# A change to a kernel

A Trainium2 kernel in raw Bass. Each change is traced through the code before it is run; then its result is given, and at the end why.

## The inputs

From the reference program:

~~~python
D_MODEL = 1024
BATCH = 1
SEQ = 256
DEPTH = 2
CTX_LEN = 256
GRID_W = 64
N_EVEN = (DEPTH + 1) // 2
N_ODD = DEPTH // 2
EPS = 1e-6
MLA_HEADS = 8
QK_NOPE = 64
QK_ROPE = 32
QK_HEAD = QK_NOPE + QK_ROPE
V_HEAD = 64
Q_LORA = 256
KV_LORA = 128
MLA_WIDTH = MLA_HEADS * V_HEAD
ROPE_BASE = 10000.0
ATTN_BLOCK = 128
S5_WIDTH = 512
S5_GROUP = 16
S5_GROUPS = S5_WIDTH // S5_GROUP
S5_STATE = 64
S5_MIN_STEP = 1e-3
S5_MAX_STEP = 1e-1
EVEN_IN = Q_LORA + KV_LORA + QK_ROPE + S5_WIDTH
EVEN_OUT = MLA_WIDTH + S5_WIDTH
HY_WIDTH = D_MODEL
FILT_EMB = 33
FILT_BANDS = (FILT_EMB - 1) // 2
FILT_HIDDEN = 64
SHORT_CONV = 3
HY_MIN_DECAY = -math.log(1e-2) / 1.5
HY_MAX_DECAY = -math.log(1e-2) / 0.3
N_EXPERTS = 64
TOP_K = 6
EXPERT_FF = 256
SHARED_FF = 256
ROUTE_SCALE = 2.5
MOE_BLOCK = 256
kernel_name = 'hybrid_mla_s5_hyena_moe_prefix_dit'
~~~

The reference program's inputs, by name, type and shape:

~~~text
x: float32 [1, 256, 1024]
c: float32 [1, 1024]
ctx: float32 [1, 256, 1024]
c_ctx: float32 [1024]
ada_w: float32 [2, 1024, 6144]
ada_b: float32 [2, 6144]
ev_w_in: float32 [1, 1024, 928]
mla_q_norm: float32 [1, 256]
mla_w_uq: float32 [1, 256, 768]
mla_kv_norm: float32 [1, 128]
mla_w_ukv: float32 [1, 128, 1024]
mla_q_qknorm: float32 [1, 96]
mla_k_qknorm: float32 [1, 96]
s5_lam_re: float32 [1, 2, 32, 64]
s5_lam_im: float32 [1, 2, 32, 64]
s5_log_step: float32 [1, 2, 32]
s5_b_re: float32 [1, 2, 32, 64, 16]
s5_b_im: float32 [1, 2, 32, 64, 16]
s5_c_re: float32 [1, 2, 32, 16, 64]
s5_c_im: float32 [1, 2, 32, 16, 64]
s5_d: float32 [1, 512]
s5_glu_w: float32 [1, 512, 512]
s5_glu_b: float32 [1, 512]
ev_w_out: float32 [1, 1024, 1024]
hy_w_in: float32 [1, 1024, 3072]
hy_conv_w: float32 [1, 3, 3072]
hy_conv_b: float32 [1, 3072]
hy_f_w1: float32 [1, 33, 64]
hy_f_b1: float32 [1, 64]
hy_f_w2: float32 [1, 64, 64]
hy_f_b2: float32 [1, 64]
hy_f_w3: float32 [1, 64, 2048]
hy_f_freq: float32 [1, 64]
hy_bias: float32 [1, 1024]
hy_w_out: float32 [1, 1024, 1024]
moe_router_w: float32 [2, 1024, 64]
moe_router_b: float32 [2, 64]
moe_w_gate: float32 [2, 64, 1024, 256]
moe_w_up: float32 [2, 64, 1024, 256]
moe_w_down: float32 [2, 64, 256, 1024]
moe_sh_gate: float32 [2, 1024, 256]
moe_sh_up: float32 [2, 1024, 256]
moe_sh_down: float32 [2, 256, 1024]
~~~

## The kernel

This version passes the check below. Parts that the changes do not touch are left out, as marked.

~~~python
import math
from contextlib import ExitStack
import numpy as np
import concourse.bass as bass
from concourse import mybir
F32 = mybir.dt.float32
U32 = mybir.dt.uint32
BF16 = mybir.dt.bfloat16
ALU = mybir.AluOpType
ACT = mybir.ActivationFunctionType
AX = mybir.AxisListType
P = 128
D = 1024
KD = D // P
L = 256
# ... lines 16 to 21 left out
NCH = 2 * L // T5
# ... lines 23 to 33 left out
S = 64
# ... lines 35 to 38 left out
SG = 8
# ... lines 40 to 44 left out
WEXP = KD * FF * 2 + (FF // P) * D
# ... lines 46 to 53 left out
    out, at = {}, 0
# ... lines 55 to 66 left out
class Chain:
    def __init__(self, eng, semaphore, sem):
        self.eng, self.own, self.sem, self.n, self.counts = eng, semaphore, sem, 0, {}
    def __call__(self, ins):
        self.n += 1
        ins.then_inc(self.own, 1)
        self.eng.wait_ge(self.own, self.n)
    def then(self, ins, name):
        self.counts[name] = self.counts.get(name, 0) + 1
        ins.then_inc(self.sem(name), 1)
        self.eng.wait_ge(self.sem(name), self.counts[name])
def program(nc, A):
    with ExitStack() as ctx:
        sems = {}
        def sem(name):
            if name not in sems:
                sems[name] = ctx.enter_context(nc.semaphore(name))
            return sems[name]
        NAR = 53120
        ar = ctx.enter_context(nc.sbuf_tensor("arena", [P, NAR], F32))
        ps = ctx.enter_context(nc.psum_tensor("ps", [P, 8, 512], F32))
# ... lines 88 to 96 left out
        def at(a, width, rows=P):
            return ar[0:rows, a:a + width]
        r_cst, r_cols, r_x, r_h = region(NCST), region(NCOLS), region(KD * L), region(2 * KD * L)
        r_mod, r_ones, r_row, r_sc = region(192), region(P), region(1024), region(16)
        r_eps, r_st, r_flag, r_pad = region(1), region(34), region(2), region(3)
        r_free = top[0]
        ident = at(r_cst, P)
        ones = at(r_ones, P)
# ... lines 105 to 111 left out
        xT = tiles(r_x, KD, L)
        hT = tiles(r_h, KD, 2 * L)
        hX = tiles(r_h, KD, L)
        sqX = tiles(r_h + KD * L, KD, L)
# ... lines 116 to 120 left out
        rsx = at(r_row, 512)
# ... lines 122 to 203 left out
        rtb = m1 + 4 * WEXP
        rw = tiles(rtb + 24 * NE, KD, NE)
        NR = 4
        rparts = at(rtb + 16 * NE, NE * NR).bitcast(BF16).rearrange("p (t e c) -> p t e c", t=2, c=NR)
# ... lines 208 to 219 left out
        def acc(k):
            return ps[:, ACC + k // 2, (k % 2) * L:(k % 2 + 1) * L]
# ... lines 222 to 237 left out
        HR, HS = tiles(ff0 + 10240, 2, HYW), tiles(ff0 + 12288, 2, HYW)
# ... lines 239 to 243 left out
        hsc = ff0 + 17024
        hns = at(hsc + 1024, 8)
        YR, YS = tiles(ff0 + 6144, 2, HYW), tiles(ff0 + 8192, 2, HYW)
        ytmp = tiles(ff0 + 4096, 2, HYW)
        assert hsc + 1040 <= NAR, hsc
# ... lines 249 to 252 left out
        def scol(li, j, k, m=0):
            return mod[:, li, j, k, m:m + 1]
# ... lines 255 to 288 left out
        def _(sp):
            def load(dst, src, name, n=16):
                sp.dma_start(dst, src).then_inc(sem(name), 16)
            def ada_load(i):
                for half in range(2):
                    if i == FIRST:
                        sp.wait_ge(sem("kk_mm"), 2)
                    elif half == 0:
                        sp.wait_ge(sem("ada_used"), i - FIRST)
                    else:
                        sp.wait_ge(sem("ada_mm"), i)
                    load(ada_half[:, half], A["ada_w"][i][:, 4 * half:4 * half + 4], f"ada_in{half}")
            load(at(r_cols, NCOLS), A["cols"], "small_in")
            load(at(r_cst, NCST), A["cst"], "small_in")
            load(xT, A["xT"], "x_in")
            load(at(rh, NS5P), A["s5p"], "s5p_in")
            load(cx, A["ctxT"], "ctx_in")
            for i in range(FIRST):
                load(ada_first[i], A["ada_w"][i], f"ada_c{i}")
            load(w_in[:, :, 0:UOFF], A["w_in"][:, :, 0:UOFF], "win_in")
            load(w_in[:, :, UOFF:], A["w_in"][:, :, UOFF:], "uw_in")
            load(w_uq, A["w_uq"], "uw_in")
            load(w_ukv, A["w_ukv"], "uw_in")
            sp.wait_ge(sem("u_evicted"), 4)
            load(scr["u_scr"].rearrange("(i p) t c -> p i (t c)", p=P), u_sb.rearrange("p i t c -> p i (t c)"), "uscr_out")
            sp.wait_ge(sem("uscr_out"), 16)
            sp.wait_ge(sem("ctab_ready"), 1)
            for t in range(T5):
                load(U[t * C5:(t + 1) * C5], scr["u_scr"][:, t].rearrange("(g p) c -> p g c", p=C5), "U_in")
            ada_load(4)
            sp.wait_ge(sem("kk_ready"), 1)
            for q in range(4):
                load(scr["k_scr"].rearrange("r (i q) n -> r i q n", q=4)[:, :, q], kk[32 * q:32 * q + 32].rearrange("p i j c -> p i (j c)"), "kscr_out")
            ada_load(5)
            ada_load(6)
            sp.wait_ge(sem("kscr_out"), 64)
            sp.wait_ge(sem("bt_turned"), 16)
            for t in range(T5):
                for g2 in range(2):
                    load(toep[t * C5:(t + 1) * C5].rearrange("p (g b) m -> p g b m", b=2)[:, :, g2],
                         scr["k_scr"][g2 * C5:(g2 + 1) * C5, :, (T5 - 1 - t) * C5:(2 * T5 - 1 - t) * C5], "toep_in")
            for i in range(7, OUT_AT + 3):
                ada_load(i)
            sp.wait_ge(sem("pv_mm"), HEADS)
            load(w_out, A["ev_w_out"], "wout_in")
            load(glu_w, A["glu_w"], "glu_in")
# ... lines 335 to 341 stand in the diff
                load(wring[:, 5], A["w_shared"][li], "w_shared")
                for e in range(4):
                    load(wring[:, e], A["w_experts"][li, e], f"w_slot{e}")
                sp.wait_ge(sem("hrow_ready"), 4 * (li + 1))
                load(scr["h_scr"].rearrange("(t p) n -> p t n", p=P), xg[:, 0:2], "hscr_out")
                sp.wait_ge(sem("idx_ready"), 2 * li + 2)
                load(wring[:, 4], A["w_experts"][li, 4], "w_slot4")
                sp.wait_ge(sem("sh_down"), li + 1)
                load(wring[:, 5], A["w_experts"][li, 5], "w_slot5")
                for e in range(RING, NE):
                    sp.wait_ge(sem("dn_mm"), li * NP + (e - RING) // 2 + 1)
                    load(wring[:, slot_of(e)], A["w_experts"][li, e], f"w_slot{slot_of(e)}")
                sp.wait_ge(sem("dn_mm"), (li + 1) * NP)
                def more(s, i):
                    sp.wait_ge(sem(f"ov_d{li}"), i * OVD + OVD * NE * (s - 1) + 1)
# ... lines 357 to 363 stand in the diff
                load(hyw[:, i % 3], A["hy_w_in"][i], f"hyw_in{i % 3}")
                if i == 0:
                    load(at(hc0, NHCST), A["hcst"], "fw_in")
                    load(f_w1, A["f_w1"], "fw_in")
                    load(f_w2, A["f_w2"], "fw_in")
                    load(f_w3, A["f_w3"], "fw_in")
# ... lines 370 to 378 stand in the diff
            ch.then(pool.memset(ones, 1.0), "ones_ready")
            ch(pool.memset(st[:, 0], 0.0))
            lam8 = pw[:, :, 8]
            A8, B8 = tiles(tmp5, 2, NT5), tiles(tmp5 + 64, 2, NT5)
            t1, t2 = tiles(tmp5 + 128, 2, NT5), tiles(tmp5 + 192, 2, NT5)
            pool.wait_ge(sem("kvl_evicted"), 2)
            pool.wait_ge(sem("proj_mm"), 7)
            ch.then(pool.tensor_copy(kh[NOPE:QKH], krl[NOPE:QKH].unsqueeze(1).broadcast_to([ROPE, HEADS, 2 * L])), "kr_copied")
            pool.wait_ge(sem("lam8_ready"), 1)
            pool.wait_ge(sem("est_ready"), 8)
            for k in range(NCH):
                a = k % 2 if k < NCH // 2 else 2 + k - NCH // 2
                b = (k + 1) % 2 if k + 1 < NCH // 2 else 2 + k + 1 - NCH // 2
                ins = pool.tensor_tensor(t1, A8, st[:, a], ALU.mult)
                ch(ins)
# ... lines 394 to 398 left out
            def moe_pool(li):
# ... lines 400 to 402 left out
                def stand(name, count):
                    pool.wait_ge(sem(name), count)
                    ch.then(pool.tensor_tensor(pads, ones[:, 0:1], ones[:, 0:1], ALU.add), "stood")
# ... lines 406 to 413 left out
                def more(s, i):
                    pool.wait_ge(sem(f"ov_d{li}"), i * OVD + OVD * NE * (s - 1) + OV_INDEX)
                    pool.wait_ge(sem(f"ov_t{li}"), i + NE * (s - 1) + 1)
                    pool.tensor_tensor(ov_pad, ones[:, 0:1], ones[:, 0:1], ALU.add).then_inc(sem(f"ov_t{li}"), 1)
                    gather(xg[0:S, 0], ib[:, 0:1], f"ov_q{li}")
                pool.memset(ov_pad, 0.0).then_inc(sem(f"ov_t{li}"), 1)
                overflow(li, pool, more)
            pads, ov_pad = at(r_pad, 1), at(r_pad + 1, 1)
            moe_pool(0)
            moe_pool(1)
        @block.tensor
        def _(pe):
            def mm(out, lhsT, rhs, start, stop, skip=False):
                return pe.matmul(out, lhsT, rhs, start=start, stop=stop, skip_group_check=skip)
            def sum_squares(src, bank, n):
# ... lines 429 to 434 stand in the diff
                    pe.wait_ge(sem("ctab_ready"), 1)
                else:
                    pe.wait_ge(sem("kh_evicted"), HEADS)
                for i in range(2):
                    for d in range(2):
                        j0 = 0 if d == 0 else 1
                        off = (2 * i + d) * TW
                        for b, tab in ((bdr, ctr), (bdi, ctn)):
                            for q in range(4):
                                g = 8 * half + 4 * i + q
                                last = mm(ps[32 * q:32 * q + 32, bank, off:off + TW], b[:, 2 * g + d],
# ... lines 446 to 465 left out
            pe.wait_ge(sem("squared"), 2)
            sum_squares(hT, 0, 512).then_inc(sem("norm_mm"), 1)
# ... lines 468 to 478 left out
            for bank, c0, m in ((0, QL, P), (1, QL + KVL - NOPE, QKH)):
                for k in range(KD):
                    if bank == 0:
                        pe.wait_ge(sem("h_ctx"), k + 1)
                        pe.wait_ge(sem("h_x"), k + 1)
                    last = mm(ps[0:m, bank, :], w_in[:, k, c0:c0 + m], hT[:, k], k == 0, k == KD - 1)
# ... lines 485 to 496 left out
            pe.wait_ge(sem("squared"), 3)
            for i in range(2):
                last = mm(ps[:, 7, 0:L], ones, sql[:, 0, i * L:(i + 1) * L], i == 0, i == 1)
            last.then_inc(sem("norm_mm"), 1)
            pe.wait_ge(sem("squared"), 4)
            mm(ps[:, 1, :], ones, sql[:, 1], True, True).then_inc(sem("norm_mm"), 1)
# ... lines 503 to 566 left out
            def over_features(o, h, a, n):
                return mm(o, ident[0:HEADS, h:h + 1].broadcast_to([HEADS, QKH]), rkq[:, a:a + n], True, True)
# ... lines 569 to 684 left out
                last.then_inc(sem("mix_mm"), 1)
            def moe_pe(li):
                def turn(out, in_, one, first):
                    return mm(out, in_, one, True, True) if first else pe.transpose(out, in_, one)
                def gate_up_half(n, k0):
                    for k in range(k0, k0 + 4):
                        for g in range(2):
                            rows = slice(g * S, (g + 1) * S)
                            last = mm(ps[rows, GU, :], xgT[:, n % 2, k, rows], gate_up(slot_of(2 * n + g), k), k == 0, k == KD - 1)
                    return last
                def turn_rows(n):
                    pe.wait_ge(sem(f"gath{n % GD}"), 16 * (li * len(range(n % GD, NP, GD)) + n // GD + 1))
                    for k in range(KD):
                        last = turn(ps[:, DN + k // 4, (k % 4) * P:(k % 4 + 1) * P], xg[:, n % GD, k * P:(k + 1) * P], ident, k == 0)
                    last.then_inc(sem("tx_mm"), 1)
                def to_tokens(n, ks):
                    for k in ks:
# ... lines 702 to 713 stand in the diff
                    for c in range(2):
                        for k in range(4):
                            last = pe.transpose(ps[:, 2 * t + c, k * P:(k + 1) * P], hX[:, 4 * c + k, t * P:(t + 1) * P], ident)
                        last.then_inc(sem("hrow_mm"), 1)
                pe.wait_ge(sem("w_shared"), 16 * (li + 1))
                def shared_gate_up(c):
                    for k in range(KD):
                        last = mm(ps[:, 6 + c // 2, (c % 2) * L:(c % 2 + 1) * L], gate_up(5, k)[:, c * P:(c + 1) * P], hX[:, k], k == 0, k == KD - 1)
                    return last
                def find_tokens(q):
                    pe.wait_ge(sem("sel_ready"), li * (NE // SG) + q + 1)
# ... lines 725 to 729 left out
                def shared_down(k):
                    for f in range(2):
                        last = mm(acc(k), w_down(5, f, k // 4)[:, (k % 4) * P:(k % 4 + 1) * P], hTs[:, f], k % 2 == 0 and f == 0, False, skip=True)
# ... lines 733 to 737 left out
                m0, m1_ = at(rtb + 10 * NE, NE), at(rtb + 11 * NE, NE)
                mm(ps[:, 0, 0:NE], mcst("tri"), m0, True, True)
                mm(ps[:, 0, NE:2 * NE], ones, m0, True, False)
                mm(ps[:, 0, NE:2 * NE], mcst("tri"), m1_, False, True)
                mm(ps[:, 0, 2 * NE:3 * NE], ones, m0, True, False)
                mm(ps[:, 0, 2 * NE:3 * NE], ones, m1_, False, True).then_inc(sem("pos_mm"), 1)
# ... lines 744 to 792 left out
                def more(s, i):
# ... lines 794 to 811 left out
                    last.then_inc(ovp, 1)
                    pe.wait_ge(ovd, i * OVD + OVD * base + OV_HIDDEN_TURNED)
                    for c in range(2):
                        for f in range(2):
                            last = mm(ps[0:S, DN + c, :], hT2[:, f, 0:S], w_down(0, f, c), f == 0, f == 1)
                    last.then_inc(ovp, 1)
                    pe.wait_ge(ovd, i * OVD + OVD * base + OV_ROWS)
                    for k in range(KD):
                        last = mm(acc(k), yr[0:S, k * P:(k + 1) * P], ov_oh, False, True, skip=True)
                    last.then_inc(ovp, 1)
                overflow(li, pe, more)
            moe_pe(0)
# ... lines 824 to 838 stand in the diff
                    pe.wait_ge(sem("fw_in"), 64)
                    mm(ps[0:FH, 4, 0:L], f_w1, hcst("zemb", 1, FE), True, True).then_inc(sem("filter_mm"), 1)
                if i == 1:
                    pe.wait_ge(sem("hid_ready"), 1)
                    mm(ps[0:FH, 5, 0:L], f_w2, hid[:, 0], True, True).then_inc(sem("filter_mm"), 1)
                if i == 2:
                    pe.wait_ge(sem("hid_ready"), 2)
                    filter_rows(0)
                if i == 3:
# ... lines 848 to 854 stand in the diff
                    last.then_inc(sem("filter_mm"), 1)
            pe.wait_ge(sem("hf_comb"), 1)
            pe.wait_ge(sem("hn_read"), 1)
            for w, (mat, src) in enumerate((("fc", 0), ("fs", 2))):
                for m in range(2):
                    for c in range(2):
                        n = w * 4 + m * 2 + c
                        if n >= 4:
                            pe.wait_ge(sem("H_evicted"), n - 3)
                        for k in range(2):
                            last = mm(ps[:, 4 + n % 4, :], hcst(mat)[:, k, m * P:(m + 1) * P], hf[:, src + k, c * 512:(c + 1) * 512], k == 0, k == 1)
                        last.then_inc(sem("filter_mm"), 1)
# ... lines 867 to 882 left out
            for j in range(KD):
                for w, (mat, src) in enumerate((("ic", YR), ("is", YS))):
                    for k in range(2):
                        last = mm(ps[:, j // 2, (j % 2) * L:(j % 2 + 1) * L], src[:, k, j * P:(j + 1) * P], hcst(mat)[:, k], w == 0 and k == 0, w == 1 and k == 1)
# ... lines 887 to 892 left out
                last.then_inc(sem("mix_mm"), 1)
            moe_pe(1)
        @block.scalar
        def _(act):
            ch = Chain(act, sem("act_chain"), sem)
            def f(out, in_, func, **kw):
                return act.activation(out, in_, func, **kw)
            act.wait_ge(sem("small_in"), 32)
            ch.then(f(sc, col("c", 0, 16).rearrange("p (k m) -> p k m", m=2), ACT.Silu), "sc_ready")
            def rms(bank, n, count, name, rows=P, width=D, out=None):
                act.wait_ge(sem(name), count)
                return f(out if out is not None else stx[:, 0:n], ps[0:rows, bank, 0:n], ACT.Sqrt, scale=1.0 / width, bias=at(r_eps, 1, rows))
            act.wait_ge(sem("x_in"), 16)
            ch.then(f(hT[:, :, L:2 * L], xT, ACT.Square), "squared")
# ... lines 907 to 909 left out
            ch.then(f(hT[:, :, 0:L], cx, ACT.Square), "squared")
# ... lines 911 to 915 left out
            ch.then(rms(0, 512, 1, "norm_mm", out=rs0), "rms_ready")
# ... lines 917 to 922 left out
            for k in range(KD):
                f(hT[:, k, L:2 * L], hT[:, k, L:2 * L], ACT.Identity, scale=scol(0, 1, k), bias=scol(0, 0, k)).then_inc(sem("h_x"), 1)
# ... lines 925 to 930 left out
            ch.then(f(sql[:, 0], ql.rearrange("p k t -> p (k t)"), ACT.Square), "squared")
            ch.then(f(sql[:, 1], kvl, ACT.Square), "squared")
# ... lines 933 to 944 left out
            ch.then(rms(7, L, 2, "norm_mm", width=QL, out=rsx[:, 0:L]), "rms_ready")
            ch.then(rms(1, 512, 3, "norm_mm", width=KVL), "rms_ready")
# ... lines 947 to 956 left out
            def square_head(n):
                if n >= 3:
                    act.wait_ge(sem("rot_mm"), n - 2)
                src = qh[:, 2 * n:2 * n + 2].rearrange("p h t -> p (h t)") if n < 4 else kh[:, n - 4]
                ch.then(f(sqh[:, n % 3], src, ACT.Square), "sq_head")
# ... lines 962 to 968 left out
            ch.then(f(rkq[:, 2 * L:3 * L], ps[0:HEADS, 5, 0:L], ACT.Sqrt, scale=1.0 / QKH, bias=at(r_eps, 1, HEADS)), "qrms")
            act.wait_ge(sem("rot_mm"), 12)
            ch.then(f(rkq[:, 0:2 * L], ps[0:HEADS, 6, :], ACT.Sqrt, scale=1.0 / QKH, bias=at(r_eps, 1, HEADS)), "qrms")
            def est_evict(b):
                act.wait_ge(sem("head_mm"), 16 + b + 1)
                r, g0 = b % 2, (b // 2) * 8
                src = ps[:, 3 + b % 4, :].rearrange("p (g d c) -> p g d c", d=2, c=NCH)
                dst = est[:, :, r, g0:g0 + 8].rearrange("p s (g d) -> p g d s", d=2)
                ch(f(dst[:, :, 0], src[:, :, 0], ACT.Copy))
                ch(f(dst[:, :, 1, 0:XCH], src[:, :, 1, XCH - 1::-1], ACT.Copy))
                ch.then(f(dst[:, :, 1, XCH:NCH], src[:, :, 1, NCH - 1:XCH - 1:-1], ACT.Copy), "est_ready")
# ... lines 980 to 1000 left out
            for n in range(2 * HEADS):
# ... lines 1002 to 1004 left out
                ch.then(f(prob[:, n % 3], ps[:, score_bank[n % 3], :], ACT.Exp, scale=QKH ** -0.5, bias=at(r_st + n, 1), accum_out=at(r_st + 16 + n, 1)), "exp_done")
# ... lines 1006 to 1012 left out
            for i in range(OUT_AT - 1, NADC - 2):
                ada_evict(act, f, ch, i)
                ada_copy(act, f, ch, i)
            act.wait_ge(sem("yT_mm"), 1)
            for b in range(2):
                ins = f(zT[:, 2 * b:2 * b + 2].rearrange("p i (c t) -> p i t c", t=T5),
                        ps[:, 5 + b, :].rearrange("p (i t c) -> p i t c", i=2, t=T5), ACT.Gelu_apprx_tanh)
                ch.then(ins, "z_ready")
            ada_evict(act, f, ch, NADC - 2)
            ada_copy(act, f, ch, NADC - 2)
            ada_evict(act, f, ch, NADC - 1)
            for j in range(4):
# ... lines 1025 to 1034 stand in the diff
                    act.wait_ge(sem("hrow_mm"), 4 * li + n + 1)
                    ch.then(f(xg[:, n // 2, (n % 2) * 512:(n % 2 + 1) * 512], ps[:, n, :], ACT.Copy), "hrow_ready")
                act.wait_ge(sem("sh_gu"), 2 * li + 1)
                f(sgs, ps[:, 6, :], ACT.Silu).then_inc(sem("sh_sg"), 1)
                def turned_rows(n):
                    act.wait_ge(sem("tx_mm"), li * NP + n + 1)
                    f(xgT[:, n % 2, 0:4].rearrange("p k t -> p (k t)"), ps[:, DN, :], ACT.Copy).then_inc(sem("xt_act"), 1)
                turned_rows(0)
                for n in range(NP):
                    if n + 1 < NP:
                        turned_rows(n + 1)
                    act.wait_ge(sem("gu_mm"), li * NP + n + 1)
                    if n >= 1:
                        act.wait_ge(sem("h_done"), li * NP + n)
                    f(sg, ps[:, GU, 0:FF], ACT.Silu).then_inc(sem("sg_ready"), 1)
                    act.wait_ge(sem("dn_mm"), li * NP + n + 1)
                    f(yb[:, 0, 512:], ps[:, DN + 1, :], ACT.Copy).then_inc(sem("y_act"), 1)
                    act.wait_ge(sem("y_dve"), 2 * (li * NP + n) + 1)
                    f(yb[:, 1], yr, ACT.Copy).then_inc(sem("y_act"), 1)
                def more(s, i):
                    act.wait_ge(sem(f"ov_p{li}"), i * OVP + OVP * NE * (s - 1) + 3)
# ... lines 1056 to 1064 stand in the diff
                    act.wait_ge(sem("conv_done"), i - 1)
                for hb in range(2):
                    ins = f(pp[:, i % 2, 2 * hb:2 * hb + 2].rearrange("p i t -> p (i t)"), ps[:, 2 * (i % 2) + hb, :], ACT.Copy)
                    if hb == 0:
                        ch(ins)
                    else:
                        ch.then(ins, "hyp_evicted")
                if i < 2:
                    act.wait_ge(sem("hid_arg"), i + 1)
                    ch.then(f(hid[:, i], at(hsc, L, FH), ACT.Sin), "hid_ready")
                if i == 3:
                    act.wait_ge(sem("hf_ready"), 8)
                    ch.then(f(hsq, hf, ACT.Square), "squared")
                if i == 4:
                    act.wait_ge(sem("filter_mm"), 10 + 1)
                    ch.then(f(hns, ps[:, 4, 0:8], ACT.Sqrt, bias=at(r_eps, 1)), "hn_read")
            for n in range(8):
                act.wait_ge(sem("filter_mm"), 11 + n + 1)
                dst = (HR if n < 4 else HS)[:, n // 2 % 2, (n % 2) * 512:(n % 2 + 1) * 512]
                ch.then(f(dst, ps[:, 4 + n % 4, :], ACT.Copy), "H_evicted")
# ... lines 1085 to 1089 left out
        def _(dve):
            ch = Chain(dve, sem("dve_chain"), sem)
            tt, ts, stt = dve.tensor_tensor, dve.tensor_scalar, dve.scalar_tensor_tensor
            M, AD, SU = ALU.mult, ALU.add, ALU.subtract
            ch.then(dve.memset(at(r_eps, 1), EPS), "cleared")
# ... lines 1095 to 1107 left out
            def reduced(out, x, t, quarter):
                ch(ts(t, x, 1.0 / TWO_PI, 0.25 * quarter, M, AD))
                ch(ts(t, t, ROUND, None, AD))
                ch(ts(t, t, ROUND, None, SU))
                ch(stt(out, t, -PI_HI, x, M, AD))
                ch(stt(out, t, -PI_LO, out, M, AD))
                if quarter:
                    ch(ts(out, out, quarter * math.pi / 2, None, AD))
                ch(ts(out, out, PI_SAFE, -PI_SAFE, ALU.min, ALU.max))
            ch(ts(sm(7), s5("lre"), -1e-4, None, ALU.min))
# ... lines 1118 to 1120 left out
            ch(ts(sm(10), sm(8), 0.0, None, AD))
            reduced(sm(3), sm(10), sm(9), 1)
            ch.then(ts(sm(9), sm(9), 0.0, None, M), "s5_arg")
# ... lines 1124 to 1130 left out
            def pb(a, n):
                return tuple(pw[:, r, a:a + 1].broadcast_to([P, n, NT5]) for r in range(2))
# ... lines 1133 to 1139 left out
            ch(ts(B8[:, 0], pw[:, 1, 8], -1.0, None, M))
            ch.then(dve.tensor_copy(B8[:, 1], pw[:, 1, 8]), "lam8_ready")
            dve.wait_ge(sem("rms_ready"), 1)
            ch(dve.reciprocal(rs0, rs0))
            for v, src, r in ((hT[:, :, 0:L], cx, rs0[:, 0:L]), (hT[:, :, L:2 * L], xT, rs0[:, L:2 * L])):
                ch(tt(v, src, r.unsqueeze(1).broadcast_to([P, KD, L]), M))
# ... lines 1146 to 1149 left out
            ch(ts(sm(17), pw[:, 0, 1], -1.0, None, AD))
            ch(tt(sm(18), sm(7), sm(16), M))
            ch(tt(sm(19), s5("lim"), sm(16), M))
            ch(ts(sm(19), sm(19), -1.0, None, M))
            cmul((sm(20), sm(21)), (sm(17), pw[:, 1, 1]), (sm(18), sm(19)), sm(22))
            def over(v):
                return v.rearrange("p (t c) -> p t c", c=1).broadcast_to([P, NT5, C5])
            cmul((fb[:, 0], fb[:, 1]), (s5("br"), s5("bi")), (over(sm(20)), over(sm(21))), fb_tmp)
            for g2 in range(2):
                rows = slice(g2 * N5, (g2 + 1) * N5)
                ch(dve.tensor_copy(bdr[rows, :, g2 * C5:(g2 + 1) * C5], fb[rows, 0]))
                ch(dve.tensor_copy(bdi[rows, :, g2 * C5:(g2 + 1) * C5], fb[rows, 1]))
            dve.wait_ge(sem("ada_turned"), FIRST)
            ch(tt(modc[:, 0:16].rearrange("p c m -> p (c m)"), ps[:, 3, 0:32], col("ada_b", 0, 32), AD))
            ch.then(ts(mod[:, 0, 1], mod[:, 0, 1], 1.0, None, AD), "first_mod")
            rms_n = [3]
            def inv_rms(n):
# ... lines 1167 to 1178 stand in the diff
                if q >= 2:
                    dve.wait_ge(sem("bt_turned"), 4 * (q - 1))
                for d in range(2):
                    gs = slice(4 * q, 4 * q + 4)
                    def B(r):
                        return fb[:, r].rearrange("p (g d) c -> p g d c", d=2)[:, gs, d].unsqueeze(2).broadcast_to([P, 4, T5, C5])
                    def W(r):
                        v = pw[:, r, 0:8].rearrange("p j (g d) -> p g d j", d=2)[:, gs, d]
                        v = v[:, :, ::-1] if d == 0 else v
                        return v.unsqueeze(3).broadcast_to([P, 4, T5, C5])
                    o = [bt[:, q % 2, r].rearrange("p (g d) (j c) -> p g d j c", d=2, c=C5)[:, :, d] for r in range(2)]
# ... lines 1190 to 1194 left out
                    ins = tt(o[1], o[1], bt_tmp, AD)
                    ch(ins) if d == 0 else ch.then(ins, "bt_ready")
# ... lines 1197 to 1199 left out
            def chunk_table(i):
                part, step = i // 6, i % 6
                d, gs = part // 2, slice(8 * (part % 2), 8 * (part % 2) + 8)
                def C(v):
                    return v[:, gs, d].unsqueeze(2).broadcast_to([P, 8, 9, C5])
                def W(r):
                    v = pw[:, r, :].rearrange("p j (g d) -> p g d j", d=2)[:, :, d]
                    v = v if d == 0 else v[:, :, ::-1]
                    return v[:, gs].unsqueeze(3).broadcast_to([P, 8, 9, C5])
# ... lines 1209 to 1219 left out
                else:
                    ins = stt(q.rearrange("p g j c -> p g (j c)"), q.rearrange("p g j c -> p g (j c)"), -1.0,
                              t.rearrange("p g j c -> p g (j c)"), M, SU)
                    ch(ins) if i < CTAB_STEPS - 1 else ch.then(ins, "ctab_ready")
            for i in range(16):
                chunk_table(i)
            dve.wait_ge(sem("rms_ready"), 2)
            ch(dve.reciprocal(rsx[:, 0:L], rsx[:, 0:L]))
            ch(stt(ql[:, 0], ql[:, 0], col("qn", 0), rsx[:, 0:L], M, M))
            ch.then(stt(ql[:, 1], ql[:, 1], col("qn", 1), rsx[:, 0:L], M, M), "ql_normed")
            dve.wait_ge(sem("rms_ready"), 3)
            ch(dve.reciprocal(stx, stx))
            ch.then(stt(kvl, kvl, col("kvn"), stx, M, M), "kvl_normed")
# ... lines 1233 to 1238 left out
            ch(tt(td, col("s5d", 0, GP, 32).rearrange("p (i q) -> p i q", q=4).unsqueeze(3).broadcast_to([32, 4, 4, C5]),
                  cst("eye16", 32).unsqueeze(1).unsqueeze(1).broadcast_to([32, 4, 4, C5]), M))
            for q in range(4):
                ch(dve.tensor_copy(td4[32 * q:32 * q + 32], td[:, :, q]))
            for half in range(2):
                dve.wait_ge(sem("kk_mm"), half + 1)
                src = ps[:, (7, 1)[half], :].rearrange("p (i d j c) -> p i d j c", d=2, j=T5, c=C5)
                gs = slice(2 * half, 2 * half + 2)
                ch(dve.tensor_copy(kk[:, gs, 0:8], src[:, :, 1]))
                ch(tt(kk[:, gs, 7], kk[:, gs, 7], src[:, :, 0, 0], AD))
                ch(dve.tensor_copy(kk[:, gs, 8:15], src[:, :, 0, 1:8]))
# ... lines 1250 to 1255 left out
            for b in range(4):
                dve.wait_ge(sem("rot_mm"), 12 + b + 1)
                v = qh[:, 2 * b:2 * b + 2].rearrange("p h t -> p (h t)")
                ch.then(stt(v, v, col("qqk", rows=QKH), ps[0:QKH, b % 3, :], M, M), "qh_normed")
            for h in range(HEADS):
                dve.wait_ge(sem("rot_mm"), 16 + h + 1)
                ch.then(stt(kh[:, h], kh[:, h], col("kqk", rows=QKH), ps[0:QKH, 3 + h % 4, :], M, M), "kh_normed")
            for first, banks, v in ((24, (0, 1, 2, 3), qh), (28, (4, 5, 6, 0), kh[:, :, L:2 * L])):
                for b in range(4):
                    dve.wait_ge(sem("rot_mm"), first + b + 1)
                    ch.then(tt(turn_tmp[:, 2 * b:2 * b + 2], ps[0:QKH, banks[b], :].rearrange("p (h t) -> p h t", h=2),
                               cst("sin", QKH).unsqueeze(1).broadcast_to([QKH, 2, L]), M), "rope_done")
                ch(tt(v, v, cst("cos", QKH).unsqueeze(1).broadcast_to([QKH, HEADS, L]), M))
                ch.then(tt(v, v, turn_tmp, AD), "rope_done")
            for n in range(2 * HEADS + 1):
                if n < 2 * HEADS:
                    dve.wait_ge(sem("scores_done"), n + 1)
                    ch(dve.tensor_reduce(at(r_st + 32, 1), ps[:, score_bank[n % 3], :], AX.X, ALU.max))
                    ch.then(ts(at(r_st + n, 1), at(r_st + 32, 1), -QKH ** -0.5, None, M), "max_done")
                if n >= 1:
# ... lines 1276 to 1278 left out
                    ch.then(ts(prob[:, k % 3], prob[:, k % 3], at(r_st + 33, 1), None, M), "prob_ready")
# ... lines 1280 to 1283 left out
                dve.wait_ge(sem("y_mm"), 2 * i + 2)
                for b in range(2):
                    ch.then(dve.tensor_copy(ys[:, i].rearrange("p t (q b) c -> p b q t c", b=2)[:, b],
                                            ps[0:XCH, 3 + 2 * (i % 2) + b, :].rearrange("p (q t c) -> p q t c", t=T5, c=C5)), "y_evicted")
            for j in range(4):
                dve.wait_ge(sem("glu_sig"), j + 1)
                if j == 0:
                    dve.wait_ge(sem("glu_mm"), 4)
                ch.then(tt(zT[:, j], zT[:, j], yT.rearrange("p i t c -> p i (t c)")[:, j], M), "s5_out")
            dve.wait_ge(sem("modc_ready"), NADC - FIRST)
            ch(tt(modc[:, 16:], modc[:, 16:], col("ada_b", 32, 160).rearrange("p (c m) -> p c m", m=2), AD))
            for li, j in ((0, 4), (1, 1), (1, 4)):
# ... lines 1296 to 1307 stand in the diff
                    return at(rtb + NE * i, NE * n)
                ch(ts(T(2, 2), T(2, 2), 1.0, None, AD))
                ch(dve.reciprocal(T(2, 2), T(2, 2)))
                for t in range(2):
                    s_, b_, top, eq, cum = T(2 + t), T(4), at(rtb + NE * 5, 8), T(7), T(8)
                    gt, w_ = T(10 + t), T(12 + t)
                    need = at(rtb + NE * 9, 1)
                    ch(tt(b_, s_, T(0), AD))
                    ch(dve.max(top, b_))
                    ch(ts(gt, b_, top[:, TOPK - 1:TOPK], None, ALU.is_gt))
                    ch(ts(eq, b_, top[:, TOPK - 1:TOPK], None, ALU.is_equal))
                    ch(dve.tensor_reduce(need, gt, AX.X, AD))
                    ch(ts(need, need, -1.0, float(TOPK), M, AD))
                    ch(dve.tensor_tensor_scan(cum, eq, eq, 0.0, AD, ALU.bypass))
                    ch(ts(cum, cum, need, None, ALU.is_le))
# ... lines 1323 to 1327 left out
                    ch(ts(rt[:, t, :, 1], w_, need, ROUTE_SCALE, M, M))
                    ch(ts(rt[:, t, :, 0], gt, 0.0, mcst("tok", t, 1), M, AD))
# ... lines 1330 to 1337 left out
                for t in range(2):
                    ch(stt(pos[:, t], ps[:, 0, t * NE:(t + 1) * NE], 1.0, T(10 + t), AD, M))
                    ch(ts(pos[:, t], pos[:, t], -1.0, None, AD))
                ch(dve.tensor_reduce(at(rtb + NE * 9, 1), ps[:, 0, 2 * NE:3 * NE], AX.X, ALU.max))
                ch(dve.tensor_copy(flags[:, li:li + 1], at(rtb + NE * 9, 1, 1)))
                def one_hot(out, slots, e):
                    return tt(out, slots.unsqueeze(1).broadcast_to([P, 2, S]), pos[:, :, bass.ds(e, 1)].broadcast_to([P, 2, S]), ALU.is_equal)
                def one_hots(b, e):
                    for t in range(2):
                        ins = tt(selg[:, b, t], mcst("iota").unsqueeze(1).broadcast_to([P, SG, S]),
                                 pos[:, t, e:e + SG].unsqueeze(2).broadcast_to([P, SG, S]), ALU.is_equal)
                    ins.then_inc(sem("sel_ready"), 1)
                def tables(a, n, done):
                    tab = ps[:, 2 if a == 0 else 1, NR * a:NR * (a + n)].rearrange("p (e c) -> p e c", c=NR)
                    tok = at(rtb + 14 * NE, n)
                    ch(ts(tok, tab[:, :, 0], 0.0, mcst("beyond"), ALU.is_equal, M))
                    ch(tt(tok, tok, tab[:, :, 0], AD))
                    ch(ts(idx[:, a:a + n], tok, -1.0, None, AD))
                    ch(ts(tokf[:, a:a + n], tab[:, :, 0], -1.0, None, AD))
# ... lines 1357 to 1380 left out
                for n in range(NP):
# ... lines 1382 to 1385 left out
                    ts(oh[:, n % 2], mcst("iota", 0, L), tokf[:, n:n + 1], None, ALU.is_equal).then_inc(sem("oh_ready"), 1)
# ... lines 1387 to 1391 left out
                    stt(hh, sg, wtab[:, n:n + 1], ps[:, GU, FF:2 * FF], M, M).then_inc(sem("h_done"), 1)
# ... lines 1393 to 1404 left out
                def more(s, i):
                    ovd, ovp = sem(f"ov_d{li}"), sem(f"ov_p{li}")
                    base, own = NE * (s - 1), [0]
                    def oc(ins):
                        own[0] += 1
                        ins.then_inc(ovd, 1)
# ... lines 1411 to 1415 left out
                    oc(ts(ov[:, 1:2], found[:, 0:1], 0.0, mcst("beyond")[0:S], ALU.is_equal, M))
                    oc(tt(ov[:, 1:2], ov[:, 1:2], found[:, 0:1], AD))
                    oc(ts(ib[:, 0:1], ov[:, 1:2], -1.0, None, AD))
                    oc(dve.tensor_copy(ov[:, 0:1], found[:, 1:2]))
                    oc(ts(ov[:, 3:4], found[:, 0:1], -1.0, None, AD))
                    oc(dve.memset(ov[:, 2:3], 0.0))
                    oc(ts(ov_oh, mcst("iota", 0, L)[0:S], ov[:, 3:4], None, ALU.is_equal))
                    dve.wait_ge(ovp, i * OVP + OVP * base + 2)
                    oc(dve.tensor_copy(xgT[:, 0, :, 0:S].rearrange("p (h k) t -> p h k t", h=2),
                                       ps[:, DN:DN + 2, 0:4 * S].rearrange("p h (k t) -> p h k t", k=4)))
                    dve.wait_ge(sem(f"ov_a{li}"), i + base + 1)
                    oc(stt(hh[0:S], sg[0:S], ov[:, 0:1], ps[0:S, GU, FF:2 * FF], M, M))
                    dve.wait_ge(ovp, i * OVP + OVP * base + 4)
                    oc(dve.tensor_copy(hT2[:, :, 0:S], ps[:, HT, 0:2 * S].rearrange("p (f t) -> p f t", f=2)))
                    dve.wait_ge(ovp, i * OVP + OVP * base + 5)
                    oc(dve.tensor_copy(yr[0:S], ps[0:S, DN:DN + 2, :].rearrange("p b n -> p (b n)")))
# ... lines 1432 to 1443 stand in the diff
                    dve.wait_ge(sem("hid_ready"), 1)
                a, t = at(hsc + L, L, FH), at(hsc + 2 * L, L, FH)
                ch(ts(a, ps[0:FH, 4 + i, 0:L], col("fb1" if i == 0 else "fb2", rows=FH), col("freq", rows=FH), AD, M))
                reduced(at(hsc, L, FH), a, t, 0)
                ch.then(ts(t, t, 0.0, None, M), "hid_arg")
            def filter_decay(t):
                for j in range(4):
                    dve.wait_ge(sem("filter_mm"), 2 + 4 * t + j + 1)
# ... lines 1452 to 1458 stand in the diff
                ch.then(dve.tensor_copy(hf[:, 2:4], zs), "hf_comb")
            for i in range(6):
                dve.wait_ge(sem("hyp_evicted"), i + 1)
                for j in range(4):
                    c = 4 * i + j
                    p_in, o = pp[:, i % 2, j], xc[:, c]
                    ch(ts(o, p_in, col("convw", 24 + c), col("convb", c), M, AD))
                    ch(stt(o[:, 1:L], p_in[:, 0:L - 1], col("convw", c), o[:, 1:L], M, AD))
                    ins = stt(o[:, 0:L - 1], p_in[:, 1:L], col("convw", 48 + c), o[:, 0:L - 1], M, AD)
                    ch(ins) if j < 3 else ch.then(ins, "conv_done")
                if i < 2:
# ... lines 1470 to 1479 left out
            ZS = ps[:, 4:8, :].rearrange("p (m c) n -> p m (c n)", m=2)
            ch(tt(YR, ZR, HR, M))
            ch(tt(ytmp, ZS, HS, M))
            ch(tt(YR, YR, ytmp, SU))
            ch(tt(YS, ZR, HS, M))
            ch(tt(ytmp, ZS, HR, M))
            ch.then(tt(YS, YS, ytmp, AD), "Y_ready")
            for j in range(KD):
                dve.wait_ge(sem("conv_mm"), j // 2 * 2 + 2)
                ch(ts(zt[:, j], zt[:, j], col("hybias", j), None, M))
                ch(stt(zt[:, j], ps[:, j // 2, (j % 2) * L:(j % 2 + 1) * L], hns[:, j:j + 1], zt[:, j], M, AD))
# ... lines 1491 to 1498 stand in the diff
    return np.ascontiguousarray(w.reshape(k // P, P, n).transpose(1, 0, 2))
def columns(v):
    return v.reshape(-1, P).T
def constants():
    c = np.zeros((P, NCST), np.float32)
    def put(name, v):
        a, w = CST[name]
        c[:v.shape[0], a:a + w] = v
    put("ident", np.eye(P, dtype=np.float32))
    t = np.arange(L)
    nf = ROPE // 4
    inv = (10000.0 ** (-np.arange(nf, dtype=np.float32) / nf)).astype(np.float32)
    ang = np.concatenate([(t // 64).astype(np.float32)[:, None] * inv, (t % 64).astype(np.float32)[:, None] * inv], -1).T
    cos, sin = np.ones((QKH, L), np.float32), np.zeros((QKH, L), np.float32)
# ... lines 1513 to 1524 left out
def hyena_constants():
# ... lines 1526 to 1531 left out
    C, S = np.cos(w).astype(np.float32), np.sin(w).astype(np.float32)
# ... lines 1533 to 1535 left out
    put("is", tiles_of(np.ascontiguousarray(S.T) / np.float32(L)))
# ... lines 1537 to 1544 left out
def routing_constants():
    c = np.zeros((P, NMCST), np.float32)
    p = np.arange(P, dtype=np.float32)[:, None]
    for name, v in (("tri", np.triu(np.ones((P, P)), 1)), ("iota", p.T[:, :S]), ("iota_more", np.arange(S, L)[None]), ("tok", p + [1, 1 + P]),
# ... lines 1549 to 1552 left out
def laid_out(i):
# ... lines 1554 to 1580 left out
    put5("lst", np.broadcast_to(i["s5_log_step"][0][:, :, None], (2, G5, N5)))
# ... lines 1582 to 1592 left out
    return {
        "cols": cols, "s5p": s5p, "cst": constants(), "hcst": hyena_constants(), "mcst": routing_constants(),
        "ada_w": np.ascontiguousarray(i["ada_w"].reshape(2, KD, P, 12, ADC).transpose(0, 3, 2, 1, 4)).reshape(NADC, P, KD, ADC),
        "xT": tiles_of(np.ascontiguousarray(i["x"][0].T)), "ctxT": tiles_of(np.ascontiguousarray(i["ctx"][0].T)),
# ... lines 1597 to 1605 left out
def kernel(**inputs):
# ... lines 1607 to 1610 left out
    A = {k[3:]: nc.dram_tensor(k, v.shape, mybir.dt.from_np(v.dtype), kind="ExternalInput").ap() for k, v in arrays.items()}
    A["out"] = nc.dram_tensor("out_x", (P, KD, L), F32, kind="ExternalOutput").ap()
    program(nc, A)
# ... lines 1614 to 1616 left out
~~~

## The check

Each version is built for the chip and then run in the instruction-level simulator with its race detector on. The run must end, and the outputs must be finite and agree with the reference within bounds. A version can fail by a data race, a semaphore race, a deadlock, NaN or inf, wrong values, a read of memory that it has not written, or a refusal by the build. The simulator fills memory that was never written with NaN and refuses most reads of bytes that still belong to an earlier tile.

## Change 1, to the kernel above

~~~diff
--- before.py
+++ after.py
@@ -335,7 +335,7 @@
             for i in range(OUT_AT + 3, NADC):
                 ada_load(i)
             def moe_loads(li):
-                sp.wait_ge(sem("x_mixed"), li + 1)
+                sp.wait_ge(sem("x_mixed"), KD * (li + 1))
                 load(rw, A["router_w"][li], "rw_in")
                 load(at(rtb, NE), A["router_b"][li:li + 1].broadcast_to([P, NE]), "rw_in")
                 load(at(r_mc, NMCST), A["mcst"], "rw_in")
@@ -357,7 +357,7 @@
                     sp.dma_start(wring[:, 0], A["w_experts"][li, i]).then_inc(sem(f"ov_w{li}"), 16)
                 overflow(li, sp, more)
             moe_loads(0)
-            sp.wait_ge(sem("moe_x"), 1)
+            sp.wait_ge(sem("moe_x"), KD)
             for i in range(6):
                 if i >= 3:
                     sp.wait_ge(sem("hy_proj"), i - 2)
@@ -370,9 +370,10 @@
             sp.wait_ge(sem("hy_proj"), 6)
             load(hyo, A["hy_w_out"], "hyo_in")
             moe_loads(1)
-            sp.wait_ge(sem("moe_x"), 2)
-            load(A["out"], xT, "out_done")
-            sp.wait_ge(sem("out_done"), 16)
+            for q in range(2):
+                sp.wait_ge(sem("moe_x"), KD + 4 * (q + 1))
+                load(A["out"][:, 4 * q:4 * q + 4], xT[:, 4 * q:4 * q + 4], "out_done")
+            sp.wait_ge(sem("out_done"), 32)
         @block.gpsimd
         def _(pool):
             ch = Chain(pool, sem("pool_chain"), sem)
@@ -429,6 +430,11 @@
                 for k in range(KD):
                     last = mm(ps[:, bank, 0:n], ones, src[:, k], k == 0, k == KD - 1)
                 return last
+            def sum_as_squared(first, bank):
+                for k in range(KD):
+                    pe.wait_ge(sem("squared"), first + k + 1)
+                    last = mm(ps[:, bank, 0:L], ones, sqX[:, k], k == 0, k == KD - 1)
+                last.then_inc(sem("norm_mm"), 1)
             def chunk_kernels(half):
                 bank = (7, 1)[half]
                 if half == 0:
@@ -702,12 +708,12 @@
                         for s in range(3):
                             last = mm(acc(k), yb[:, s, k * P:(k + 1) * P], oh[:, n % 2], False, n == NP - 1 and s == 2, skip=True)
                     return last
-                pe.wait_ge(sem("squared"), 5 + 3 * li)
-                sum_squares(sqX, 4, L).then_inc(sem("norm_mm"), 1)
-                pe.wait_ge(sem("moe_h"), li + 1)
+                sum_as_squared((4, 21)[li], 4)
                 pe.wait_ge(sem("rw_in"), 48 * (li + 1))
                 for t in range(2):
                     for k in range(KD):
+                        if t == 0:
+                            pe.wait_ge(sem("hx_ready"), 2 * KD * li + k + 1)
                         last = mm(ps[:, 5, t * NE:(t + 1) * NE], hX[:, k, t * P:(t + 1) * P], rw[:, k], k == 0, k == KD - 1)
                 last.then_inc(sem("logits"), 1)
                 for t in range(2):
@@ -824,15 +830,15 @@
             def filter_rows(t):
                 for j in range(4):
                     mm(ps[:, 4 + j, :], hid[:, 1, t * P:(t + 1) * P], f_w3[:, j * 512:(j + 1) * 512], True, True).then_inc(sem("filter_mm"), 1)
-            pe.wait_ge(sem("squared"), 6)
-            sum_squares(sqX, 6, L).then_inc(sem("norm_mm"), 1)
-            pe.wait_ge(sem("hy_h"), 1)
+            sum_as_squared(12, 0)
             for i in range(6):
                 pe.wait_ge(sem(f"hyw_in{i % 3}"), 16 * (i // 3 + 1))
                 if i >= 2:
                     pe.wait_ge(sem("hyp_evicted"), i - 1)
                 for j in range(4):
                     for k in range(KD):
+                        if i == 0 and j == 0:
+                            pe.wait_ge(sem("hx_ready"), KD + k + 1)
                         last = mm(ps[:, 2 * (i % 2) + j // 2, (j % 2) * L:(j % 2 + 1) * L], hyw[:, i % 3, k, j * P:(j + 1) * P], hX[:, k], k == 0, k == KD - 1)
                 last.then_inc(sem("hy_proj"), 1)
                 if i == 0:
@@ -848,7 +854,7 @@
                     pe.wait_ge(sem("hf_ready"), 4)
                     filter_rows(1)
                 if i == 4:
-                    pe.wait_ge(sem("squared"), 7)
+                    pe.wait_ge(sem("squared"), 21)
                     for j in range(8):
                         for k in range(4):
                             last = mm(ps[:, 4, j:j + 1], hsq[:, k, j * P:(j + 1) * P], ones[:, 0:1], k == 0, k == 3)
@@ -1025,10 +1031,19 @@
                 act.wait_ge(sem("glu_mm"), j // 2 * 2 + 2)
                 ch.then(f(yT.rearrange("p i t c -> p i (t c)")[:, j], ps[:, 5 + j // 2, (j % 2) * L:(j % 2 + 1) * L], ACT.Sigmoid, bias=col("glub", j)), "glu_sig")
             ada_copy(act, f, ch, NADC - 1)
+            def square_as_added(name, count):
+                f(at(r_pad + 2, 1), at(r_eps, 1), ACT.Sqrt)
+                for k in range(KD):
+                    act.wait_ge(sem(name), count + k + 1)
+                    f(sqX[:, k], xT[:, k], ACT.Square).then_inc(sem("squared"), 1)
+            def shifted(li, use, jsh):
+                for k in range(KD):
+                    act.wait_ge(sem("hx_scaled"), KD * use + k + 1)
+                    f(hX[:, k], hX[:, k], ACT.Identity, bias=scol(li, jsh, k)).then_inc(sem("hx_ready"), 1)
             def moe_act(li):
-                act.wait_ge(sem("x_mixed"), li + 1)
-                ch.then(f(sqX, xT, ACT.Square), "squared")
+                square_as_added("x_mixed", KD * li)
                 ch.then(rms(4, L, 4 + 2 * li, "norm_mm"), "rms_ready")
+                shifted(li, 2 * li, 3)
                 act.wait_ge(sem("logits"), li + 1)
                 ch.then(f(at(rtb + 2 * NE, 2 * NE), ps[:, 5, 0:2 * NE], ACT.Exp, scale=-1.0), "rexp")
                 for n in range(4):
@@ -1056,9 +1071,9 @@
                     f(sg[0:S], ps[0:S, GU, 0:FF], ACT.Silu).then_inc(sem(f"ov_a{li}"), 1)
                 overflow(li, act, more)
             moe_act(0)
-            act.wait_ge(sem("moe_x"), 1)
-            ch.then(f(sqX, xT, ACT.Square), "squared")
-            ch.then(rms(6, L, 5, "norm_mm"), "rms_ready")
+            square_as_added("moe_x", 0)
+            ch.then(rms(0, L, 5, "norm_mm"), "rms_ready")
+            shifted(1, 1, 0)
             for i in range(6):
                 act.wait_ge(sem("hy_proj"), i + 1)
                 if i >= 2:
@@ -1167,12 +1182,9 @@
                 rms_n[0] += 1
                 dve.wait_ge(sem("rms_ready"), rms_n[0])
                 ch(dve.reciprocal(rsx[:, 0:n], stx[:, 0:n]))
-            def scaled(dst, src, r, li, m, jsh):
-                ch(tt(dst, src, r.unsqueeze(1).broadcast_to([P, KD, L]), M))
-                modulated(dst, li, m, jsh)
-            def modulated(dst, li, m, jsh):
+            def scaled(li, jsh):
                 for k in range(KD):
-                    ch(ts(dst[:, k], dst[:, k], scol(li, jsh + 1, k, m), scol(li, jsh, k, m), M, AD))
+                    stt(hX[:, k], xT[:, k], scol(li, jsh + 1, k), rsx[:, 0:L], M, M).then_inc(sem("hx_scaled"), 1)
             for k in range(KD):
                 ts(hT[:, k, 0:L], hT[:, k, 0:L], scol(0, 1, k, 1), scol(0, 0, k, 1), M, AD).then_inc(sem("h_ctx"), 1)
             def b_tables(q):
@@ -1296,12 +1308,10 @@
                 ch(ts(mod[:, li, j], mod[:, li, j], 1.0, None, AD))
             for j in range(KD):
                 dve.wait_ge(sem("mix_mm"), j // 2 * 2 + 2)
-                ins = stt(xT[:, j], ps[:, j // 2, (j % 2) * L:(j % 2 + 1) * L], scol(0, 2, j), xT[:, j], M, AD)
-                ch(ins) if j < KD - 1 else ch.then(ins, "x_mixed")
+                stt(xT[:, j], ps[:, j // 2, (j % 2) * L:(j % 2 + 1) * L], scol(0, 2, j), xT[:, j], M, AD).then_inc(sem("x_mixed"), 1)
             def moe_dve(li):
                 inv_rms(L)
-                scaled(hX, xT, rsx[:, 0:L], li, 0, 3)
-                ch.then(ts(at(rtb + 23 * 64, 1), at(r_eps, 1), 0.0, None, M), "moe_h")
+                scaled(li, 3)
                 dve.wait_ge(sem("rexp"), li + 1)
                 dve.wait_ge(sem("rw_in"), 48 * (li + 1))
                 def T(i, n=1):
@@ -1432,12 +1442,10 @@
                     dve.wait_ge(ovp, i * OVP + OVP * base + 6)
                 overflow(li, dve, more)
                 for j in range(KD):
-                    ins = stt(xT[:, j], acc(j), scol(li, 5, j), xT[:, j], M, AD)
-                    ch(ins) if j < KD - 1 else ch.then(ins, "moe_x")
+                    stt(xT[:, j], acc(j), scol(li, 5, j), xT[:, j], M, AD).then_inc(sem("moe_x"), 1)
             moe_dve(0)
             inv_rms(L)
-            scaled(hX, xT, rsx[:, 0:L], 1, 0, 0)
-            ch.then(ts(at(hsc, 1), at(r_eps, 1), 0.0, None, M), "hy_h")
+            scaled(1, 0)
             def filter_argument(i):
                 dve.wait_ge(sem("filter_mm"), i + 1)
                 if i == 1:
@@ -1452,7 +1460,7 @@
                     ch.then(tt(hf[:, 2 * (j // 2) + t, (j % 2) * 512:(j % 2 + 1) * 512], ps[:, 4 + j, :],
                                hcst("decay")[:, t, (j % 2) * 512:(j % 2 + 1) * 512], M), "hf_ready")
             def filter_directions():
-                dve.wait_ge(sem("squared"), 7)
+                dve.wait_ge(sem("squared"), 21)
                 dve.wait_ge(sem("filter_mm"), 10 + 1)
                 ch(tt(zs, hf[:, 0:2], hf[:, 2:4], SU))
                 ch(tt(hf[:, 0:2], hf[:, 0:2], hf[:, 2:4], AD))
@@ -1491,8 +1499,7 @@
                 ch.then(tt(zt[:, j], zt[:, j], xc[:, j], M), "yh_ready")
             for j in range(KD):
                 dve.wait_ge(sem("mix_mm"), 8 + j // 2 * 2 + 2)
-                ins = stt(xT[:, j], ps[:, 4 + j // 2, (j % 2) * L:(j % 2 + 1) * L], scol(1, 2, j), xT[:, j], M, AD)
-                ch(ins) if j < KD - 1 else ch.then(ins, "x_mixed")
+                stt(xT[:, j], ps[:, 4 + j // 2, (j % 2) * L:(j % 2 + 1) * L], scol(1, 2, j), xT[:, j], M, AD).then_inc(sem("x_mixed"), 1)
             moe_dve(1)
 def tiles_of(w):
     k, n = w.shape
~~~

### Trace

1. Hunks in order.
- SP: waits on `x_mixed` become `KD * (li + 1)`, and on `moe_x` become `KD`. The output leaves in two halves, and `out_done` waits for 32.
- PE: adds `sum_as_squared(first, bank)`. It replaces the sums in bank 4 (MoE) and bank 6 (Hyena, now bank 0). `moe_h` and `hy_h` give way to per-k waits on `hx_ready`. The `hsq` wait goes from 7 to 21.
- ACT: `square_as_added` writes `r_pad + 2` and `sqX[:, k]`. `shifted` adds the bias in place on `hX`.
- DVE: `scaled` is one `stt` per k with `hx_scaled`. The residual adds increment `x_mixed` and `moe_x` once per tile, with no chain wait. `filter_directions` waits for `squared` 21.

2. Do the `squared` counts agree? Before MoE 0, four increments have been made. MoE 0 gives 5..12, and `sum_as_squared(4, 4)` waits for 5, 6, ..., 12. Hyena gives 13..20, matched by first = 12. `hsq` gives 21. MoE 1 gives 22..29, matched by first = 21. All agree.

3. `ch.then(f(hsq, hf, ACT.Square), "squared")` uses the chain's private count. After four `then` calls it waits for 5 while the semaphore already stands at 20, so this wait no longer holds ACT. Does an ACT instruction rely on it? The next printed ones evict projections. `hns` waits for `filter_mm` 11, which PE raises after its own wait for 21. DVE also waits for 21. The weakened wait loses nothing in the printed code.

4. `norm_mm` stands at 3 before MoE 0, then goes to 4, 5 and 6. ACT waits `4 + 2 * li` = 4 and 6, and 5 for Hyena. The `rms_ready` order is unchanged.

5. `hx_scaled`: uses 0, 1 and 2 produce 1..8, 9..16 and 17..24. ACT waits for `KD * use + k + 1`, with use = `2 * li` or 1. `hx_ready`: PE waits for 1..8, then `KD + k + 1` = 9..16, then `16 + k + 1` = 17..24. At t == 0 all eight k are awaited, so t == 1 is covered. In Hyena i == 0, j == 0 covers the rest likewise.

6. Is `scaled` legal and fed? `stt(hX[:, k], xT[:, k], scol(...), rsx[:, 0:L], M, M)` takes two SBUF tensors on all 128 partitions and a [P, 1] scalar, so the start quadrants are equal. `rsx` is written under `ch`, which waits. The unchained `xT` adds reach DVE's read through `x_mixed`, ACT's square, PE's sum, ACT's `rms_ready` and DVE's wait. All eight squares precede the sum's end, so `xT` is complete. The product is x·(1+scale)·r plus the shift, the same value as before.

7. Warm-up write: `region(3)` covers `r_pad + 2`. Pool's `pads` and `ov_pad` use offsets 0 and 1. `r_eps` was written at the start under "cleared". Nothing reads the result.

8. Output: `moe_x` ends at 16, and SP waits for 12 and then 16. The first half carries tiles 0..3 while DVE writes 4..7, which are disjoint. Two increments of 16 make 32.

9. Now the overlap of DVE's adds with PE's new sum. MoE 0: DVE reads `ps[:, j // 2]`, banks 0..3, and the sum writes bank 4. These are disjoint.

10. Hyena: DVE reads `acc(j)` in banks ACC..ACC+3 while the sum writes bank 0. The value of ACC is in left-out lines. The MoE's use of 0..3 for other results, and the move away from bank 6, are consistent with ACC = 4, but no printed line fixes it. Bank 0's next writer, projection i = 0, waits for `hx_ready` 9, which follows ACT's `rms` read.

11. MoE 1: DVE's Hyena residual is `stt(xT[:, j], ps[:, 4 + j // 2, (j % 2) * L:...], ...)`, which reads banks 4, 4, 5, 5, 6, 6, 7, 7. The sum is `sum_as_squared((4, 21)[li], 4)`, bank 4 again.
- j = 0: DVE waits for `mix_mm` 10, reads bank 4 columns 0..255 and raises `x_mixed` to 9.
- ACT: `square_as_added("x_mixed", 8)` waits for 9 at k = 0, writes `sqX[:, 0]` and raises `squared` to 22.
- PE: waits for 22 and writes bank 4 columns 0..255 with start set.
- j = 1: DVE waits only for `mix_mm` 10 again, then reads bank 4 columns 256..511.
Is there an edge from that read to PE's first matmul? Its completion is `x_mixed` 10, which feeds `squared` 23, and PE awaits that only before k = 1. The k = 0 matmul has no wait on it.

12. Do separate columns save it? The Trainium skill's PSUM page says two engines on one bank and quadrant at once collide even at disjoint columns, and that guarding must be by bank, not address. The surrounding code also guards by bank: `j // 2 * 2 + 2` makes DVE wait until both halves of a bank are written. The former code had the edge, since `x_mixed` came after the last add. On time alone, j = 1 is probably finished before ACT's square and PE's start, but that is not an ordering. Columns 0..255 themselves are safe, since j = 0's read leads to the matmul.

13. Does j = 2 or later touch bank 4? No: banks 5..7. The logits in bank 5 come after `hx_ready`, hence after all adds. The unordered pair is exactly DVE j = 1 against PE k = 0.

14. Early squares also write `sqX` while PE may still run later mix matmuls. Whether mix operands alias `sqX` rests on left-out lines, as do other waits on `x_mixed` or `moe_x`. No verdict is drawn from those. SP's new waits keep the router loads after all adds.

15. No cycle appears: ACT's square needs only DVE's adds, DVE's adds need mix results issued earlier on PE, and PE's sum follows them. Deadlock is not expected. Counts and values hold. The finding is the unordered access to bank 4 in MoE 1, absent in MoE 0. The forecast is a race report on that PSUM bank. The main doubt is whether the detector judges by bank and by order, or only by bytes or actual overlap.

Verdict before the run: it fails with a data race (chance of passing: 30 in 100).

### Result

The version failed with a data race.

~~~text
PsumBankConflict: PSUM bank conflict (core 0): PE WRITE(ps) and the earlier DVE READ(ps) both use PSUM bank 4, partitions 0-31, and nothing orders them: the earlier instruction is DVE instruction #763 and engine PE is only synchronized with DVE instructions through #762.
Prior Instruction I-12427 : DVE TensorScalarPtr wait:S[mix_mm]>=10 out=[dt.float32@arena_set+1365:[[53120, 128], [1, 256]]] in=[dt.float32@ps_set+2304:[[4096, 128], [1, 256]], dt.float32@arena_set+7383:[[53120, 128], [1, 1]], dt.float32@arena_set+1365:[[53120, 128], [1, 256]]] op0=AluOpType.mult reverse0=False op1=AluOpType.add reverse1=False apply_transpose=False is_tensor_scalar_addr=False is_scalar_tensor_tensor=True is_tensor_tensor_scan=False negate_second_output=False  update:S[x_mixed]++1
Current Instruction I-6196 :  PE Matmult wait:S[squared]>=22 out=[dt.float32@ps_set+2048:[[4096, 128], [1, 256]]] in=[dt.float32@arena_set+5205:[[53120, 128], [1, 256]], dt.float32@arena_set+7445:[[53120, 128], [1, 128]]] start_tensor_calc=True stop_tensor_calc=False tile_size=(128, 128) tile_position=(0, 0) 
~~~

## Trying a fix

Steps 11 to 13 found it: DVE #763 is the j = 1 add, raising `x_mixed` to 10, while PE's k = 0 matmul on bank 4 knows DVE only through #762. PE needs count 10 first; waiting on `x_mixed` itself leaves `sum_as_squared` unchanged for its other use.

~~~diff
--- before.py
+++ after.py
@@ -709,4 +709,5 @@
                             last = mm(acc(k), yb[:, s, k * P:(k + 1) * P], oh[:, n % 2], False, n == NP - 1 and s == 2, skip=True)
                     return last
+                pe.wait_ge(sem("x_mixed"), KD * li + 2)
                 sum_as_squared((4, 21)[li], 4)
                 pe.wait_ge(sem("rw_in"), 48 * (li + 1))
~~~

For li = 1 the wait is for 10, so both DVE reads of bank 4 come before the k = 0 matmul; for li = 0 it asks for 2 and is harmless. The awaited adds need only `mix_mm` 10, raised earlier on PE, so no cycle appears. The later adds read banks 5 to 7. What remains is a fault in the second MoE or the split output, which the stop may have hidden; that seems unlikely. Chance of passing: 88 in 100.

The patched version passed the check.

The run confirms that waiting for the j = 1 add removes the race report and adds no deadlock; the patched version was not run on a chip. The patch cures the fault. It gives up the overlap of PE's k = 0 matmul with that add in both MoEs; in MoE 0 this order is not needed, since the adds read banks 0 to 3. The run does not test the change's other hunks alone.

## Why change 1 failed

The Trainium skill's PSUM page gives the deciding rule: two engines need order per bank and quadrant, even at disjoint columns. Before the change, `x_mixed` rose only after the last residual add, and ACT squared the whole of `xT` before PE summed, which protected the bank. A chip errs if the accesses coincide. Nothing in the failing version's code excludes that; whether they do is not run.

The trace in hindsight. The forecast of a data race was right, by the real cause, and step 11 decided it. Step 10 called ACC = 4 consistent with the printed code and left it open. The patched version still sums in bank 0 for Hyena and passes, which speaks against ACC = 0, though it does not fix ACC. Step 12's "probably finished before" was a timing guess that no run tests. Step 14 left aliasing of `sqX` open; the patched version keeps those early squares and draws no report. It also keeps the weakened `squared` wait of step 3. Step 15's doubt is settled: for two engines in PSUM the checker judges by bank and quadrant and by order, not by bytes.

To carry over. When one completion signal for a whole loop is split into one per tile, check whether each early consumer, or an instruction on another engine that it releases in turn, touches a PSUM bank that a later trip still reads or writes with nothing else to order the two, counting by bank and quadrant rather than by columns.
